# A change to a kernel

A Trainium2 kernel in Tile. Each change is traced through the code before it is run; then its result is given, and at the end why.

## The inputs

From the reference program:

~~~python
D_MODEL = 2048
BATCH = 1
SEQ = 256
DEPTH = 1
MLA_HEADS = 16
MLA_Q_LORA = 512
MLA_KV_LORA = 512
MLA_NOPE_DIM = 128
MLA_ROPE_DIM = 64
MLA_V_DIM = 128
ROPE_THETA = 10000.0
Q_BLOCK = 128
HGRN_HEADS = 16
HGRN_EXPAND = 128
HGRN_HEAD_DIM = D_MODEL // HGRN_HEADS
HGRN_CHUNK = 64
D_FF = 5632
MACARON_SCALE = 0.5
NORM_EPS = 1e-6
MLA_WIDTH = MLA_HEADS * MLA_V_DIM
HGRN_KEY_WIDTH = HGRN_HEADS * HGRN_EXPAND
HGRN_VAL_WIDTH = HGRN_HEADS * HGRN_HEAD_DIM
IN_SPLITS = (MLA_Q_LORA, MLA_KV_LORA, MLA_ROPE_DIM, HGRN_KEY_WIDTH, HGRN_KEY_WIDTH,
             HGRN_VAL_WIDTH, HGRN_VAL_WIDTH, D_MODEL, D_MODEL)
IN_COLS = 13376
kernel_name = "hybrid_mla_hgrn2_macaron_sandwich"
_drawn_inputs = setup_inputs
def setup_inputs(seed: int = 0) -> dict:
    key = jax.random.key(seed)
    ks = jax.random.split(key, 28)
    def w(k, shape, fan_in):
        return jax.random.normal(k, shape, jnp.float32) * (fan_in ** -0.5)
    def gain(k, shape):
        return 1.0 + 0.05 * jax.random.normal(k, shape, jnp.float32)
    x = jax.random.normal(ks[0], (BATCH, SEQ, D_MODEL), jnp.float32)
    offsets = jax.random.randint(ks[1], (BATCH, 1), 0, 4096, dtype=jnp.int32)
    positions = offsets + jnp.arange(SEQ, dtype=jnp.int32)[None, :]
    return {
        "x": x,
        "positions": positions,
        "ffn1_norm_pre": gain(ks[2], (DEPTH, D_MODEL)),
        "ffn1_w_gate": w(ks[3], (DEPTH, D_MODEL, D_FF), D_MODEL),
        "ffn1_w_up": w(ks[4], (DEPTH, D_MODEL, D_FF), D_MODEL),
        "ffn1_w_down": w(ks[5], (DEPTH, D_FF, D_MODEL), D_FF),
        "ffn1_norm_post": gain(ks[6], (DEPTH, D_MODEL)),
        "mix_norm_pre": gain(ks[7], (DEPTH, D_MODEL)),
        "w_in": w(ks[8], (DEPTH, D_MODEL, IN_COLS), D_MODEL),
        "mla_q_norm": gain(ks[9], (DEPTH, MLA_Q_LORA)),
        "mla_w_q_up": w(ks[10], (DEPTH, MLA_Q_LORA, MLA_HEADS * (MLA_NOPE_DIM + MLA_ROPE_DIM)), MLA_Q_LORA),
        "mla_kv_norm": gain(ks[11], (DEPTH, MLA_KV_LORA)),
        "mla_w_kv_up": w(ks[12], (DEPTH, MLA_KV_LORA, MLA_HEADS * (MLA_NOPE_DIM + MLA_V_DIM)), MLA_KV_LORA),
        "mla_w_o": w(ks[13], (DEPTH, MLA_WIDTH, D_MODEL), MLA_WIDTH),
        "hgrn_lb_logits": 0.5 * jax.random.normal(ks[14], (DEPTH + 1, HGRN_KEY_WIDTH), jnp.float32),
        "hgrn_out_norm": gain(ks[15], (DEPTH, HGRN_HEAD_DIM)),
        "hgrn_w_o": w(ks[16], (DEPTH, HGRN_VAL_WIDTH, D_MODEL), HGRN_VAL_WIDTH),
        "w_out": w(ks[17], (DEPTH, D_MODEL, D_MODEL), D_MODEL),
        "mix_norm_post": gain(ks[18], (DEPTH, D_MODEL)),
        "ffn2_norm_pre": gain(ks[19], (DEPTH, D_MODEL)),
        "ffn2_w_gate": w(ks[20], (DEPTH, D_MODEL, D_FF), D_MODEL),
        "ffn2_w_up": w(ks[21], (DEPTH, D_MODEL, D_FF), D_MODEL),
        "ffn2_w_down": w(ks[22], (DEPTH, D_FF, D_MODEL), D_FF),
        "ffn2_norm_post": gain(ks[23], (DEPTH, D_MODEL)),
    }
def setup_inputs(seed=0):
    import zlib
    import numpy as np
    out = dict(_drawn_inputs(seed))
    spreads = {}
    factors = {'mla_q_norm': 5.985,
     'mla_kv_norm': 3.943,
     'ffn2_norm_post': 3.655,
     'hgrn_lb_logits': 6.996,
     'hgrn_out_norm': 8.0}
    for name, (base, spread) in spreads.items():
        noise = np.random.default_rng([zlib.crc32(name.encode()), seed]).standard_normal(out[name].shape)
        drawn = base * np.exp(spread * noise) if base else spread * noise
        out[name] = __import__('jax').numpy.asarray(drawn.astype(out[name].dtype))
    for name, factor in factors.items():
        out[name] = (out[name] * factor).astype(out[name].dtype)
    return out
~~~

## The kernel

This version passes the check below.

~~~python
from contextlib import ExitStack
import numpy as np
import concourse.bass as bass
import concourse.tile as tile
from concourse import mybir
from concourse._compat import with_exitstack
F32 = mybir.dt.float32
F32R = mybir.dt.float32r
BF16 = mybir.dt.bfloat16
I32 = mybir.dt.int32
AF = mybir.ActivationFunctionType
ALU = mybir.AluOpType
AX = mybir.AxisListType
PSUM = bass.MemoryType.PSUM
DRAM = bass.MemoryType.DRAM
P = 128
T = 256
NT = 2
D = 2048
KD = D // P
FF = 5632
KF = FF // P
FF_N = 512
LORA = 512
KL = LORA // P
NH = 16
ROPE = 64
HALF = ROPE // 2
EPS = 1e-6
QK_SCALE = float(192 ** -0.5)
F_MIN = float(2.0 ** -31)
LEVELS = (8, 16, 32, 64)
TWO_PI = 2.0 * np.pi
MAGIC = 1.5 * 2.0 ** 23
def _two_pi_parts():
    parts, rest = [], TWO_PI
    for _ in range(4):
        step = 2.0 ** (np.floor(np.log2(rest)) - 11)
        c = np.floor(rest / step) * step
        parts.append(float(c))
        rest -= c
    parts.append(float(np.float32(rest)))
    return parts
class Ops:
    def __init__(self, ctx, tc, a):
        self.tc, self.nc, self.a = tc, tc.nc, a
        self.const = ctx.enter_context(tc.tile_pool(name="const", bufs=1))
        self.wp = ctx.enter_context(tc.tile_pool(name="wp", bufs=1))
        self.small = ctx.enter_context(tc.tile_pool(name="small", bufs=4))
        self.hp = ctx.enter_context(tc.tile_pool(name="hp", bufs=1))
        self.mm = ctx.enter_context(tc.tile_pool(name="mm", bufs=2, space=PSUM))
        self.tp = ctx.enter_context(tc.tile_pool(name="tp", bufs=2, space=PSUM))
        self.sp = ctx.enter_context(tc.tile_pool(name="sp", bufs=2, space=PSUM))
        self.dram = ctx.enter_context(tc.tile_pool(name="dram", bufs=1, space=DRAM))
        self.slots = KF // 4
        self.early = []
        self.mhalf = self.const.tile([P, 8], F32, name="mhalf")
        self.nc.vector.memset(self.mhalf, -0.5)
        self.ident = self.const.tile([P, P], F32, name="ident")
    def fetch(self, src):
        raw = self.wp.tile([P, 1024], F32, name="raw", bufs=4)
        self.nc.sync.dma_start(out=raw, in_=src)
        return raw
    def load_w(self, src, pool=None):
        nc = self.nc
        raw = self.early.pop(0) if self.early else self.fetch(src)
        if pool is None:
            hi = self.wp.tile([P, 1024], F32R, name="whi", bufs=4)
            lo = self.wp.tile([P, 1024], F32R, name="wlo", bufs=4)
        else:
            both = pool.tile([P, 2, 1024], F32R, name="wpair", tag="s8", bufs=self.slots)
            hi, lo = both[:, 0], both[:, 1]
        nc.scalar.copy(out=hi, in_=raw)
        nc.vector.tensor_tensor(out=lo, in0=raw, in1=hi.bitcast(F32), op=ALU.subtract)
        return hi, lo
    def gemm_t(self, w, act, kt):
        nc = self.nc
        ps = self.mm.tile([P, 2, 512], F32, name="mm")
        for g in range(kt // 4):
            hi, lo = self.load_w(w[g])
            for i in range(4):
                k = g * 4 + i
                for j in range(2):
                    c = slice(i * 256 + j * P, i * 256 + (j + 1) * P)
                    both = act(k)
                    if k == 0:
                        nc.tensor.matmul(ps[:, j], hi[:, c], both, start=True, stop=False)
                        nc.tensor.matmul(ps[:, j, 0:T], lo[:, c], both[:, 0], start=False, stop=False)
                    else:
                        nc.tensor.matmul(ps[:, j, 0:T], lo[:, c], both[:, 0], start=False, stop=False)
                        nc.tensor.matmul(ps[:, j], hi[:, c], both, start=False, stop=k == kt - 1)
        return ps
    def total(self, out, ps):
        self.nc.scalar.copy(out=out, in_=ps[:, :, T:512])
        self.nc.vector.tensor_tensor(out=out, in0=out, in1=ps[:, :, 0:T], op=ALU.add)
    def _tok(self, ps, hi, lo, act, k, kt, i, n, tt):
        nc = self.nc
        r, c, both, o = slice(tt * P, (tt + 1) * P), slice(i * n, (i + 1) * n), act(k), ps[tt][:, 0:n]
        nc.tensor.matmul(o, both[:, 0, r], hi[:, c], start=k == 0, stop=False)
        nc.tensor.matmul(o, both[:, 0, r], lo[:, c], start=False, stop=False)
        nc.tensor.matmul(o, both[:, 1, r], hi[:, c], start=False, stop=k == kt - 1)
    def gemm_n(self, w, act, kt, n=512, late=0, pool=None, own=0, between=None):
        kg = 1024 // n
        banks = self.mm.tile([P, 2, 512], F32, name="mm")
        ps = [banks[:, 0], self.mm.tile([P, 2, 512], F32, name="mm")[:, 1] if late else banks[:, 1]]
        held = []
        for g in range(kt // kg):
            hold = g * kg >= kt - late
            hi, lo = self.load_w(w[g], pool if hold and g * kg >= kt - late + own * kg else None)
            for i in range(kg):
                k = g * kg + i
                self._tok(ps, hi, lo, act, k, kt, i, n, 0)
                if hold:
                    held.append((hi, lo, k, i))
                else:
                    self._tok(ps, hi, lo, act, k, kt, i, n, 1)
        if between is not None:
            between(ps)
        for hi, lo, k, i in held:
            self._tok(ps, hi, lo, act, k, kt, i, n, 1)
        return ps if late else banks
    def split(self, dst_hi, dst_lo, src):
        self.nc.scalar.copy(out=dst_hi, in_=src)
        self.nc.vector.tensor_tensor(out=dst_lo, in0=src, in1=dst_hi.bitcast(F32), op=ALU.subtract)
    def square_sum(self, acc, src):
        junk = self.small.tile([P, 512], BF16, name="junk", bufs=1)
        self.nc.scalar.activation(out=junk[:, 0:src.shape[-1]], in_=src, func=AF.Square, accum_out=acc)
    def rstd_of(self, ssq, n, width, half=False):
        f = 4.0 if half else 1.0
        ms = self.small.tile([P, n], F32, name="ms")
        self.nc.vector.tensor_scalar(out=ms, in0=ssq, scalar1=f / width, scalar2=f * EPS, op0=ALU.mult, op1=ALU.add)
        r = self.small.tile([P, n], F32, name="rs")
        self.nc.gpsimd.tensor_tensor(out=r, in0=ms, in1=self.mhalf[:, 0:n], op=ALU.pow)
        return r
    def row_rstd(self, ssq, half=False):
        s = self.small.tile([P, 1], F32, name="sum4")
        self.nc.vector.tensor_reduce(out=s, in_=ssq, axis=AX.X, op=ALU.add)
        return self.rstd_of(s, 1, D, half)
    def ssq4(self):
        return self.small.tile([P, 4], F32, name="ssq4", bufs=8)
    def bcast(self, name, c):
        w = self.small.tile([P, 512], F32, name="wbc", bufs=4)
        self.nc.sync.dma_start(out=w, in_=self.a[name][:, c * 512:(c + 1) * 512].broadcast_to([P, 512]))
        return w
    def transposed(self, src, act, c, tt):
        pt = self.tp.tile([P, 4, P], F32, name="tp")
        for i in range(4):
            self.nc.tensor.transpose(out=pt[:, i], in_=src[:, i * P:(i + 1) * P], identity=self.ident)
        r = slice(tt * P, (tt + 1) * P)
        self.split(act[:, 0, c * 4:c * 4 + 4, r], act[:, 1, c * 4:c * 4 + 4, r], pt)
    def prenorm(self, x, ssq, wname, act, tt, ws=None):
        rstd = self.row_rstd(ssq)
        for c in range(4):
            w = ws[c] if ws else self.bcast(wname, c)
            xn = self.small.tile([P, 512], F32, name="xn", bufs=2)
            self.nc.vector.scalar_tensor_tensor(out=xn, in0=x[:, c * 512:(c + 1) * 512], scalar=rstd, in1=w,
                                                op0=ALU.mult, op1=ALU.mult)
            self.transposed(xn, act, c, tt)
    def weighted(self, ps, c, z, yssq, wname):
        self.square_sum(yssq[:, c:c + 1], ps)
        w = self.bcast(wname, c)
        self.nc.vector.tensor_tensor(out=z[:, c * 512:(c + 1) * 512], in0=ps, in1=w, op=ALU.mult)
    def residual(self, x, z, yssq, half, done):
        rstd = self.row_rstd(yssq, half)
        for c in range(4):
            cs = slice(c * 512, (c + 1) * 512)
            self.nc.vector.scalar_tensor_tensor(out=x[:, cs], in0=z[:, cs], scalar=rstd, in1=x[:, cs],
                                                op0=ALU.mult, op1=ALU.add)
            done(c, cs)
    def closing(self, w, act, kt, late, own, pool, post, half, x_src, x_dst, nxt):
        z = [pool.tile([P, D], F32, name=f"z{tt}") for tt in range(NT)]
        yssq = [self.ssq4() for _ in range(NT)]
        for c in range(3):
            ps = self.gemm_n(w[c], act, kt)
            for tt in range(NT):
                self.weighted(ps[:, tt], c, z[tt], yssq[tt], post)
        x = [pool.tile([P, D], F32, name="x", tag="s8", bufs=self.slots) for tt in range(NT)]
        for tt in range(NT):
            self.nc.sync.dma_start(out=x[tt], in_=x_src[tt])
        def end(ps, tt):
            self.weighted(ps[tt], 3, z[tt], yssq[tt], post)
            ssq = self.ssq4()
            def done(c, cs):
                if nxt[0]:
                    self.square_sum(ssq[:, c:c + 1], x[tt][:, cs])
                self.nc.sync.dma_start(out=x_dst[tt, :, cs], in_=x[tt][:, cs])
            self.residual(x[tt], z[tt], yssq[tt], half, done)
            if nxt[0]:
                self.prenorm(x[tt], ssq, nxt[0], nxt[1], tt)
        ps = self.gemm_n(w[3], act, kt, late=late, pool=pool, own=own, between=lambda ps: end(ps, 0))
        end(ps, 1)
@with_exitstack
def layer_kernel(ctx, tc, a, out):
    nc = tc.nc
    V, S, G = nc.vector, nc.scalar, nc.gpsimd
    ops = Ops(ctx, tc, a)
    x_mid = [ops.dram.tile([NT, P, D], F32, name=f"x_mid{i}") for i in range(2)]
    def operand(name):
        t = ops.hp.tile([P, 2, KD, T], F32R, name=name, tag="H")
        return t, lambda k: t[:, :, k, :]
    def ffn(n, act, fp, x_src, x_dst, nxt):
        at = [fp.tile([P, 2, 4, T], F32R, name="at", tag="s8", bufs=ops.slots) for _ in range(KF // 4)]
        wg, wu = a[f"ffn{n}_w_gate"], a[f"ffn{n}_w_up"]
        pg = ops.gemm_n(a[f"ffn{n}_w_gate0"], act, KD, late=KD, pool=fp, own=4)
        pu = ops.gemm_n(a[f"ffn{n}_w_up0"], act, KD, late=KD, pool=fp, own=4)
        for tt in range(NT):
            sg = ops.small.tile([P, 512], F32, name="xn", bufs=2)
            S.activation(out=sg, in_=pg[tt], func=AF.Silu)
            V.tensor_tensor(out=sg, in0=sg, in1=pu[tt], op=ALU.mult)
            ops.transposed(sg, at[0], 0, tt)
        for c in range((FF - FF_N) // 256):
            pg = ops.gemm_t(wg[c], act, KD)
            sg = fp.tile([P, 2, T], F32, name="sg", bufs=2)
            ops.total(sg, pg)
            S.activation(out=sg, in_=sg, func=AF.Silu)
            pu = ops.gemm_t(wu[c], act, KD)
            su = ops.small.tile([P, 2, T], F32, name="m", bufs=2)
            ops.total(su, pu)
            V.tensor_tensor(out=sg, in0=sg, in1=su, op=ALU.mult)
            k = FF_N // P + 2 * c
            t, i = at[k // 4], k % 4
            ops.split(t[:, 0, i:i + 2], t[:, 1, i:i + 2], sg)
        new = operand(f"after{n}") if nxt else (None, None)
        ops.closing(a[f"ffn{n}_w_down"], lambda k: at[k // 4][:, :, k % 4, :], KF, 16, 3, fp,
                    f"ffn{n}_norm_post", True, x_src, x_dst, (nxt, new[0]))
        return new
    def fpool(n):
        return tc.tile_pool(name=f"ffn{n}", bufs=1, reuse_waits="tile")
    with fpool(1) as fp:
        h1, act = operand("h1")
        x0 = [fp.tile([P, D], F32, name="x", tag="s8", bufs=ops.slots) for _ in range(NT)]
        ssq = [ops.ssq4() for _ in range(NT)]
        def load_x(tt):
            for c in range(4):
                cs = slice(c * 512, (c + 1) * 512)
                nc.sync.dma_start(out=x0[tt][:, cs], in_=a["x"][tt, :, cs])
        load_x(0)
        nc.sync.dma_start(out=ops.ident, in_=a["ident"])
        ws = [ops.bcast("ffn1_norm_pre", c) for c in range(4)]
        ops.early = [ops.fetch(a["ffn1_w_gate0"][g]) for g in range(2)]
        load_x(1)
        for tt in range(NT):
            for c in range(4):
                ops.square_sum(ssq[tt][:, c:c + 1], x0[tt][:, c * 512:(c + 1) * 512])
            ops.prenorm(x0[tt], ssq[tt], None, h1, tt, ws)
        hm, h = ffn(1, act, fp, a["x"], x_mid[0], "mix_norm_pre")
        c_q = ops.gemm_n(a["w_cq"][0], h, KD, late=KD, pool=fp, own=4)
    mix = ExitStack()
    mx = mix.enter_context(tc.tile_pool(name="mix", bufs=1, reuse_waits="tile"))
    ga = mx.tile([P, KD, T], F32, name="ga")
    def gate_a(c):
        pg = ops.gemm_t(a["w_ga"][c], h, KD)
        g = ga[:, 2 * c:2 * c + 2]
        ops.total(g, pg)
        S.activation(out=g, in_=g, func=AF.Sigmoid)
    def gate_b(c):
        pg = ops.gemm_t(a["w_gb"][c], h, KD)
        t = gbp.tile([P, 2, T], F32, name="gb", bufs=3)
        ops.total(t, pg)
        S.activation(out=t, in_=t, func=AF.Sigmoid)
        return t
    oa = mx.tile([P, 2, NH, T], F32R, name="oa", tag="o")
    with tc.tile_pool(name="mla", bufs=1, reuse_waits="tile") as mp:
        mla(ops, mp, c_q, hm, h, oa, gate_a)
    gate_a(6)
    gate_a(7)
    for c in range(8):
        py = ops.gemm_t(a["mla_w_o"][c], lambda k: oa[:, :, k, :], KD)
        m = ops.small.tile([P, 2, T], F32, name="m", bufs=2)
        ops.total(m, py)
        g = ga[:, 2 * c:2 * c + 2]
        G.tensor_tensor(out=g, in0=g, in1=m, op=ALU.mult)
    ob = mx.tile([P, 2, NH, T], F32R, name="ob", tag="o")
    gbp = mix.enter_context(tc.tile_pool(name="gbp", bufs=3, reuse_waits="tile"))
    with tc.tile_pool(name="hgrn", bufs=1, reuse_waits="tile") as gp:
        hgrn(ops, gp, h, ob)
    with tc.tile_pool(name="mg", bufs=1, side="right", reuse_waits="tile") as mgp:
        mg = mgp.tile([P, 2, KD, T], F32R, name="mg")
        gts = [gate_b(0), gate_b(1)]
        for c in range(8):
            if c < 6:
                gts.append(gate_b(c + 2))
            py = ops.gemm_t(a["hgrn_w_o"][c], lambda k: ob[:, :, k, :], KD)
            m = ops.small.tile([P, 2, T], F32, name="m", bufs=2)
            cs = slice(2 * c, 2 * c + 2)
            ops.total(m, py)
            G.tensor_tensor(out=m, in0=m, in1=gts[c], op=ALU.mult)
            G.tensor_tensor(out=m, in0=m, in1=ga[:, cs], op=ALU.add)
            ops.split(mg[:, 0, cs], mg[:, 1, cs], m)
        mix.close()
        h2, act = operand("h2")
        with tc.tile_pool(name="yp", bufs=1, reuse_waits="tile") as yp:
            ops.slots = 7
            ops.closing(a["w_out"], lambda k: mg[:, :, k, :], KD, 16, 3, yp, "mix_norm_post", False,
                        x_mid[0], x_mid[1], ("ffn2_norm_pre", h2))
    ops.slots = KF // 4
    with fpool(2) as fp:
        ffn(2, act, fp, x_mid[1], out, None)
def rope_tables(ops, pool):
    nc, a = ops.nc, ops.a
    V, S = nc.vector, nc.scalar
    pos_i = pool.tile([P, NT], I32, name="pos_i")
    nc.sync.dma_start(out=pos_i, in_=a["positions"])
    pos = pool.tile([P, NT], F32, name="pos")
    V.tensor_copy(out=pos, in_=pos_i)
    freq = pool.tile([P, HALF], F32, name="freq")
    nc.sync.dma_start(out=freq, in_=a["inv_freq"].broadcast_to([P, HALF]))
    n = NT * HALF
    ang = pool.tile([P, n], F32, name="ang")
    for tt in range(NT):
        V.tensor_scalar(out=ang[:, tt * HALF:(tt + 1) * HALF], in0=freq, scalar1=pos[:, tt:tt + 1],
                        scalar2=None, op0=ALU.mult)
    def nearest(dst, src, step):
        V.tensor_scalar(out=dst, in0=src, scalar1=MAGIC * step, scalar2=MAGIC * step, op0=ALU.add, op1=ALU.subtract)
    turns = pool.tile([P, n], F32, name="turns")
    parts = [pool.tile([P, n], F32, name=f"part{i}") for i in range(3)]
    for use in ((2, 1, 0), (0,)):
        V.tensor_scalar(out=turns, in0=ang, scalar1=1.0 / TWO_PI, scalar2=None, op0=ALU.mult)
        for i in use:
            nearest(parts[i], turns, 2.0 ** (10 * i))
            if i:
                V.tensor_tensor(out=turns, in0=turns, in1=parts[i], op=ALU.subtract)
        for c in _two_pi_parts():
            for i in use:
                V.scalar_tensor_tensor(out=ang, in0=parts[i], scalar=-c, in1=ang, op0=ALU.mult, op1=ALU.add)
    V.tensor_scalar(out=ang, in0=ang, scalar1=3.1415925, scalar2=-3.1415925, op0=ALU.min, op1=ALU.max)
    sin = pool.tile([P, NT, HALF], F32, name="sin")
    cos = pool.tile([P, NT, HALF], F32, name="cos")
    S.activation(out=sin.rearrange("p a b -> p (a b)"), in_=ang, func=AF.Sin)
    S.activation(out=turns, in_=ang, func=AF.Sin, scale=0.5)
    V.tensor_tensor(out=turns, in0=turns, in1=turns, op=ALU.mult)
    V.tensor_scalar(out=cos.rearrange("p a b -> p (a b)"), in0=turns, scalar1=-2.0, scalar2=1.0, op0=ALU.mult,
                    op1=ALU.add)
    return cos, sin
def mla(ops, mp, c_q, hm, h, oa, gate):
    nc, a, small, tp, sp, ident = ops.nc, ops.a, ops.small, ops.tp, ops.sp, ops.ident
    V, S, G = nc.vector, nc.scalar, nc.gpsimd
    def latent(ps, name, norm):
        w = ops.bcast(norm, 0)
        res = mp.tile([P, 2, KL, T], F32R, name=name)
        for tt in range(NT):
            ssq = small.tile([P, 1], F32, name="cssq")
            y = ps[tt] if isinstance(ps, list) else ps[:, tt]
            ops.square_sum(ssq, y)
            rstd = ops.rstd_of(ssq, 1, LORA)
            cn = small.tile([P, LORA], F32, name="xn", bufs=2)
            V.scalar_tensor_tensor(out=cn, in0=y, scalar=rstd, in1=w, op0=ALU.mult, op1=ALU.mult)
            ops.transposed(cn, res, 0, tt)
        return lambda k: res[:, :, k, :]
    def rope(dst, src, tt, n):
        s1, s2 = src[:, :, 0:HALF], src[:, :, HALF:ROPE]
        cb = cos[:, tt].unsqueeze(1).broadcast_to([P, n, HALF])
        sb = sin[:, tt].unsqueeze(1).broadcast_to([P, n, HALF])
        t1 = mp.tile([P, n, HALF], F32, name="rt", bufs=2)
        V.tensor_tensor(out=dst[:, :, 0:HALF], in0=s1, in1=cb, op=ALU.mult)
        V.tensor_tensor(out=t1, in0=s2, in1=sb, op=ALU.mult)
        G.tensor_tensor(out=dst[:, :, 0:HALF], in0=dst[:, :, 0:HALF], in1=t1, op=ALU.subtract)
        t2 = mp.tile([P, n, HALF], F32, name="rt", bufs=2)
        V.tensor_tensor(out=dst[:, :, HALF:ROPE], in0=s1, in1=sb, op=ALU.mult)
        V.tensor_tensor(out=t2, in0=s2, in1=cb, op=ALU.mult)
        G.tensor_tensor(out=dst[:, :, HALF:ROPE], in0=dst[:, :, HALF:ROPE], in1=t2, op=ALU.add)
    cos, sin = rope_tables(ops, mp)
    amask = mp.tile([P, 3, P], F32, name="amask")
    nc.sync.dma_start(out=amask, in_=a["amask"])
    cq = latent(c_q, "cqT", "mla_q_norm")
    ckv = latent(ops.gemm_n(a["w_ckv"][0], h, KD), "ckvT", "mla_kv_norm")
    hi, lo = ops.load_w(a["w_krope"][0])
    ps = ops.mm.tile([P, 2, 512], F32, name="mm")
    for k in range(KD):
        c = slice(k * ROPE, (k + 1) * ROPE)
        o = ps[0:ROPE, 0, 0:T]
        nc.tensor.matmul(o, hi[:, c], hm[:, 0, k, :], start=k == 0, stop=False)
        nc.tensor.matmul(o, hi[:, c], hm[:, 1, k, :], start=False, stop=False)
        nc.tensor.matmul(o, lo[:, c], hm[:, 0, k, :], start=False, stop=k == KD - 1)
    krt = mp.tile([ROPE, T], F32, name="krt")
    V.tensor_copy(out=krt, in_=ps[0:ROPE, 0, 0:T])
    gate(0)
    kr = mp.tile([P, NT, 2, ROPE], F32, name="kr")
    pt = tp.tile([P, 4, P], F32, name="tp")
    for tt in range(NT):
        nc.tensor.transpose(out=pt[:, tt, 0:ROPE], in_=krt[:, tt * P:(tt + 1) * P], identity=ident[0:ROPE, 0:ROPE])
    for tt in range(NT):
        rope(kr[:, tt, 0:1], pt[:, tt, 0:ROPE].unsqueeze(1), tt, 1)
        V.tensor_copy(out=kr[:, tt, 1], in_=kr[:, tt, 0])
    krT = mp.tile([P, T], F32, name="krT")
    pt = tp.tile([P, 4, P], F32, name="tp")
    for tt in range(NT):
        nc.tensor.transpose(out=pt[:, tt], in_=kr[:, tt].rearrange("p a b -> p (a b)"), identity=ident)
    V.tensor_copy(out=krT, in_=pt[:, 0:2].rearrange("p a b -> p (a b)"))
    qrT = mp.tile([P, NH // 2, T], F32, name="qrT")
    def q_rope(c):
        ps = ops.gemm_n(a["w_q_rope"][c], cq, KL)
        for tt in range(NT):
            qr = small.tile([P, 8, ROPE], F32, name="xn", bufs=2)
            rope(qr, ps[:, tt].rearrange("p (a b) -> p a b", b=ROPE), tt, 8)
            pt = tp.tile([P, 4, P], F32, name="tp")
            for i in range(4):
                nc.tensor.transpose(out=pt[:, i], in_=qr[:, 2 * i:2 * i + 2].rearrange("p a b -> p (a b)"),
                                    identity=ident)
            S.copy(out=qrT[:, 4 * c:4 * c + 4, tt * P:(tt + 1) * P], in_=pt)
    def heads_in(pair):
        qn = mp.tile([P, 2, T], F32, name="qn", bufs=3)
        ops.total(qn, ops.gemm_t(a["w_q_nope"][pair], cq, KL))
        kn = mp.tile([P, 2, T], F32, name="kn", bufs=3)
        ops.total(kn, ops.gemm_t(a["w_k_nope"][pair], ckv, KL))
        ps = ops.gemm_n(a["w_v"][pair], ckv, KL, n=256)
        v = mp.tile([P, NT, 256], F32, name="v", bufs=3)
        S.copy(out=v, in_=ps[:, :, 0:256])
        return pair, qn, kn, v
    def attend(pair, qn, kn, v):
        po = tp.tile([P, 2, T], F32, name="tp")
        for j in range(2):
            b = slice(j * ROPE, (j + 1) * ROPE)
            ps = sp.tile([P, 3, P], F32, name="sp")
            for qt in range(2):
                n = (qt + 1) * P
                q = slice(qt * P, (qt + 1) * P)
                o = ps[:, qt:qt + qt + 1].rearrange("p a b -> p (a b)")
                nc.tensor.matmul(o, qn[:, j, q], kn[:, j, 0:n], start=True, stop=False)
                nc.tensor.matmul(o, qrT[b, pair, q], krT[b, 0:n], start=False, stop=True)
            s = mp.tile([P, 3, P], F32, name="s", bufs=3)
            V.scalar_tensor_tensor(out=s, in0=ps, scalar=QK_SCALE, in1=amask, op0=ALU.mult, op1=ALU.add)
            neg = small.tile([P, 2], F32, name="neg")
            V.tensor_reduce(out=neg[:, 0:1], in_=s[:, 0], axis=AX.X, op=ALU.max)
            V.tensor_reduce(out=neg[:, 1:2], in_=s[:, 1:3].rearrange("p a b -> p (a b)"), axis=AX.X, op=ALU.max)
            V.tensor_scalar(out=neg, in0=neg, scalar1=-1.0, scalar2=None, op0=ALU.mult)
            den = small.tile([P, 2], F32, name="den")
            S.activation(out=s[:, 0], in_=s[:, 0], func=AF.Exp, bias=neg[:, 0:1], accum_out=den[:, 0:1])
            S.activation(out=s[:, 1:3], in_=s[:, 1:3], func=AF.Exp, bias=neg[:, 1:2], accum_out=den[:, 1:2])
            inv = small.tile([P, 2], F32, name="inv")
            V.reciprocal(out=inv, in_=den)
            V.tensor_scalar(out=s[:, 0], in0=s[:, 0], scalar1=inv[:, 0:1], scalar2=None, op0=ALU.mult)
            V.tensor_scalar(out=s[:, 1:3], in0=s[:, 1:3], scalar1=inv[:, 1:2], scalar2=None, op0=ALU.mult)
            pt = sp.tile([P, 3, P], F32, name="sp")
            for b3 in range(3):
                nc.tensor.transpose(out=pt[:, b3], in_=s[:, b3], identity=ident)
            pT = mp.tile([P, 3, P], F32, name="pT", bufs=2)
            S.copy(out=pT, in_=pt)
            hd = j * P
            nc.tensor.matmul(po[:, j], v[:, 0, hd:hd + P], pT[:, 0:2].rearrange("p a b -> p (a b)"),
                             start=True, stop=False)
            nc.tensor.matmul(po[:, j, P:T], v[:, 1, hd:hd + P], pT[:, 2], start=False, stop=True)
        ops.split(oa[:, 0, 2 * pair:2 * pair + 2], oa[:, 1, 2 * pair:2 * pair + 2], po)
    q_rope(0)
    nxt = heads_in(0)
    gate(1)
    q_rope(1)
    for pair in range(8):
        cur = nxt
        if pair < 7:
            nxt = heads_in(pair + 1)
        attend(*cur)
        if pair % 2 == 0:
            gate(2 + pair // 2)
def hgrn(ops, gp, h, ob):
    nc, a, small, tp, sp, ident = ops.nc, ops.a, ops.small, ops.tp, ops.sp, ops.ident
    V, S, G = nc.vector, nc.scalar, nc.gpsimd
    nlev = len(LEVELS) + 1
    masks = gp.tile([P, nlev, 2, P], I32, name="masks")
    nc.sync.dma_start(out=masks, in_=a["hmask"])
    onw = gp.tile([P, P], F32, name="onw")
    nc.sync.dma_start(out=onw, in_=a["hgrn_out_norm"].broadcast_to([P, P]))
    lg = gp.tile([P, 2, NH], F32, name="lg")
    nc.sync.dma_start(out=lg, in_=a["hgrn_lb_logits"])
    mxl = gp.tile([P, NH], F32, name="mxl")
    V.tensor_tensor(out=mxl, in0=lg[:, 0], in1=lg[:, 1], op=ALU.max)
    for i in range(2):
        V.tensor_tensor(out=lg[:, i], in0=lg[:, i], in1=mxl, op=ALU.subtract)
    S.activation(out=lg, in_=lg, func=AF.Exp)
    V.tensor_tensor(out=mxl, in0=lg[:, 0], in1=lg[:, 1], op=ALU.add)
    V.reciprocal(out=mxl, in_=mxl)
    lb = gp.tile([P, NH], F32, name="lb")
    V.tensor_tensor(out=lb, in0=lg[:, 0], in1=mxl, op=ALU.mult)
    lb1 = gp.tile([P, NH], F32, name="lb1")
    V.tensor_scalar(out=lb1, in0=lb, scalar1=-1.0, scalar2=1.0, op0=ALU.mult, op1=ALU.add)
    def pair_in(pr):
        tmp = lambda: gp.tile([P, 2, 2, P], F32, name="tmp", bufs=2)
        def total(t, ps):
            o = t.rearrange("p t j n -> p j t n")
            half = lambda s: ps[:, :, s * T:(s + 1) * T].rearrange("p j (t n) -> p j t n", n=P)
            S.copy(out=o, in_=half(1))
            V.tensor_tensor(out=o, in0=o, in1=half(0), op=ALU.add)
        q = gp.tile([P, 2, 2, P], F32, name="q", bufs=2)
        sg = tmp()
        total(q, ops.gemm_t(a["w_hq"][pr], h, KD))
        S.activation(out=sg, in_=q, func=AF.Sigmoid)
        V.tensor_tensor(out=q, in0=q, in1=sg, op=ALU.mult)
        f = gp.tile([P, 2, 2, P], F32, name="f", bufs=2)
        sf = tmp()
        total(sf, ops.gemm_t(a["w_hf"][pr], h, KD))
        S.activation(out=sf, in_=sf, func=AF.Sigmoid)
        for j in range(2):
            c = slice(2 * pr + j, 2 * pr + j + 1)
            G.tensor_scalar(out=f[:, :, j], in0=sf[:, :, j], scalar1=lb1[:, c], scalar2=lb[:, c], op0=ALU.mult,
                            op1=ALU.add)
        k = gp.tile([P, 2, 2, P], F32, name="k", bufs=2)
        G.tensor_scalar(out=k, in0=f, scalar1=-1.0, scalar2=1.0, op0=ALU.mult, op1=ALU.add)
        G.tensor_scalar(out=f, in0=f, scalar1=F_MIN, scalar2=None, op0=ALU.max)
        ps = ops.gemm_n(a["w_hi"][pr], h, KD, n=256)
        v = gp.tile([P, NT, 256], F32, name="hv", bufs=2)
        S.copy(out=v, in_=ps[:, :, 0:256])
        ps = ops.gemm_n(a["w_hg"][pr], h, KD, n=256)
        gt = gp.tile([P, NT, 256], F32, name="hg", bufs=2)
        S.activation(out=gt, in_=ps[:, :, 0:256], func=AF.Sigmoid)
        V.tensor_tensor(out=gt, in0=gt, in1=ps[:, :, 0:256], op=ALU.mult)
        gv = gt.rearrange("p t (c b) -> p (t c) b", b=P)
        G.tensor_tensor(out=gv, in0=gv, in1=onw.unsqueeze(1).broadcast_to([P, 4, P]), op=ALU.mult)
        return pr, q, f, k, v, gt
    def view(t, start, dims):
        return bass.AP(t.tensor, t.offset + start, [list(t.ap[0])] + [list(d) for d in dims])
    def scan(pr, q, f, k, v, gt):
        pre = f
        suf = gp.tile([P, 2, 2, P], F32, name="suf")
        sT = gp.tile([P, 2, 2, P], F32, name="sT", bufs=2)
        cT = gp.tile([P, 2, P], F32, name="cT", bufs=2)
        G.memset(sT, 0.0)
        G.memset(suf, 1.0)
        def part(t, n, early):
            a0, a1 = (0, n) if early else (n, 0)
            return view(t, a0, [[256 + a1 - a0, 2], [2 * n, 128 // n], [1, n]])
        def ends(t, n, early):
            a0, a1 = (n - 1, n) if early else (2 * n - 1, 0)
            return view(t, a0, [[256 + a1 - a0, 2], [2 * n, 128 // n], [0, n]])
        def halves(t, n, tt, early):
            off = n if early == bool(tt) else 0
            return view(t, 256 * tt + off, [[2 * n, 128 // n], [1, n]])
        def placed(t, n, tt, early):
            off = n if early == bool(tt) else 0
            return view(t, off, [[2 * n, 128 // n], [1, n]])
        def double(n):
            V.tensor_tensor(out=part(suf, n, True), in0=part(suf, n, True), in1=ends(pre, n, False), op=ALU.mult)
            V.tensor_tensor(out=part(pre, n, False), in0=part(pre, n, False), in1=ends(pre, n, True), op=ALU.mult)
        def pick(lev, ps):
            m = masks[:, lev].unsqueeze(2).broadcast_to([P, 2, 2, P])
            V.copy_predicated(sT, m, ps)
        double(1)
        double(2)
        A = gp.tile([P, 2, 2, P], F32, name="A8")
        B = gp.tile([P, 2, 2, P], F32, name="B8")
        inv = gp.tile([P, 2, 2, P], F32, name="inv")
        n = 4
        V.reciprocal(out=part(inv, n, True), in_=part(suf, n, True))
        V.reciprocal(out=part(inv, n, False), in_=part(pre, n, False))
        V.tensor_tensor(out=part(A, n, True), in0=part(q, n, True), in1=part(inv, n, True), op=ALU.mult)
        V.tensor_tensor(out=part(A, n, False), in0=part(q, n, False), in1=part(pre, n, False), op=ALU.mult)
        V.tensor_tensor(out=part(B, n, True), in0=part(k, n, True), in1=part(suf, n, True), op=ALU.mult)
        V.tensor_tensor(out=part(B, n, False), in0=part(k, n, False), in1=part(inv, n, False), op=ALU.mult)
        ps = sp.tile([P, 2, 2, P], F32, name="sp")
        for tt in range(NT):
            for j in range(2):
                nc.tensor.matmul(ps[:, tt, j], B[:, tt, j], A[:, tt, j], start=True, stop=True)
        pick(0, ps)
        double(4)
        for i, n in enumerate(LEVELS):
            A = gp.tile([P, 2, P], F32, name="A", bufs=3)
            B = gp.tile([P, 2, P], F32, name="B", bufs=3)
            for tt in range(NT):
                V.tensor_tensor(out=placed(A, n, tt, False), in0=halves(q, n, tt, False), in1=halves(pre, n, tt, False),
                                op=ALU.mult)
                V.tensor_tensor(out=placed(B, n, tt, True), in0=halves(k, n, tt, True), in1=halves(suf, n, tt, True),
                                op=ALU.mult)
            ps = sp.tile([P, 2, 2, P], F32, name="sp")
            for j in range(2):
                nc.tensor.matmul(ps[:, 0, j], B[:, j], A[:, j], start=True, stop=True)
            pick(i + 1, ps[:, 0:1].broadcast_to([P, 2, 2, P]))
            double(n)
        V.tensor_tensor(out=q[:, 1], in0=q[:, 1], in1=pre[:, 1], op=ALU.mult)
        V.tensor_tensor(out=k[:, 0], in0=k[:, 0], in1=suf[:, 0], op=ALU.mult)
        ps = sp.tile([P, 2, 2, P], F32, name="sp")
        for j in range(2):
            nc.tensor.matmul(ps[:, 0, j], k[:, 0, j], q[:, 1, j], start=True, stop=True)
        S.copy(out=cT, in_=ps[:, 0])
        po = tp.tile([P, 4, P], F32, name="tp")
        ssq = small.tile([P, 4], F32, name="ossq")
        for j in range(2):
            hs = slice(j * P, (j + 1) * P)
            nc.tensor.matmul(po[:, 2 * j], sT[:, 0, j], v[:, 0, hs], start=True, stop=True)
            nc.tensor.matmul(po[:, 2 * j + 1], sT[:, 1, j], v[:, 1, hs], start=True, stop=False)
            nc.tensor.matmul(po[:, 2 * j + 1], cT[:, j], v[:, 0, hs], start=False, stop=True)
        for u in range(4):
            ops.square_sum(ssq[:, u:u + 1], po[:, u])
        rstd = ops.rstd_of(ssq, 4, P)
        on = small.tile([P, 4, P], F32, name="xn", bufs=2)
        V.tensor_tensor(out=on, in0=po, in1=rstd.unsqueeze(2).broadcast_to([P, 4, P]), op=ALU.mult)
        for j in range(2):
            V.tensor_tensor(out=on[:, 2 * j:2 * j + 2], in0=on[:, 2 * j:2 * j + 2], in1=gt[:, :, j * P:(j + 1) * P],
                            op=ALU.mult)
        pt = tp.tile([P, 4, P], F32, name="tp")
        for u in range(4):
            nc.tensor.transpose(out=pt[:, u], in_=on[:, u], identity=ident)
        o = pt.rearrange("p (j t) b -> p j (t b)", j=2)
        ops.split(ob[:, 0, 2 * pr:2 * pr + 2], ob[:, 1, 2 * pr:2 * pr + 2], o)
    pend = None
    for pr in range(8):
        new = pair_in(pr)
        if pend is not None:
            scan(*pend)
        pend = new
    scan(*pend)
def _tiles(w, cols, group):
    k, c = w.shape
    return np.ascontiguousarray(
        w.reshape(k // (group * P), group, P, c // cols, cols).transpose(3, 0, 2, 1, 4)
    ).reshape(c // cols, k // (group * P), P, group * cols)
def _tokens(x):
    return np.concatenate([x[:P], x[P:][::-1]])
def _layout(i):
    i = {k: np.asarray(v) for k, v in i.items()}
    f = {}
    f["x"] = _tokens(i["x"].reshape(T, D)).reshape(NT, P, D)
    f["positions"] = _tokens(i["positions"].reshape(T)).reshape(NT, P).T.astype(np.int32, copy=False)
    for n in (1, 2):
        for u in ("gate", "up"):
            w = i[f"ffn{n}_w_{u}"][0]
            f[f"ffn{n}_w_{u}0"] = _tiles(w[:, :FF_N], 512, 2)[0]
            f[f"ffn{n}_w_{u}"] = _tiles(w[:, FF_N:], 256, 4)
        f[f"ffn{n}_w_down"] = _tiles(i[f"ffn{n}_w_down"][0], 512, 2)
        f[f"ffn{n}_norm_pre"] = i[f"ffn{n}_norm_pre"]
        f[f"ffn{n}_norm_post"] = i[f"ffn{n}_norm_post"]
    for name in ("mix_norm_pre", "mix_norm_post", "mla_q_norm", "mla_kv_norm", "hgrn_out_norm"):
        f[name] = i[name]
    w = i["w_in"][0]
    f["w_cq"] = _tiles(w[:, 0:512], 512, 2)
    f["w_ckv"] = _tiles(w[:, 512:1024], 512, 2)
    f["w_krope"] = _tiles(w[:, 1024:1088], ROPE, 16)[0]
    s = 1088
    for name in ("w_hq", "w_hf", "w_hi", "w_hg", "w_ga", "w_gb"):
        f[name] = _tiles(w[:, s:s + D], 256, 4)
        s += D
    qu = i["mla_w_q_up"][0].reshape(LORA, NH, 192)
    f["w_q_nope"] = _tiles(qu[:, :, :128].reshape(LORA, -1), 256, 4)
    f["w_q_rope"] = _tiles(qu[:, :, 128:].reshape(LORA, -1), 512, 2)
    ku = i["mla_w_kv_up"][0].reshape(LORA, NH, 256)
    f["w_k_nope"] = _tiles(ku[:, :, :128].reshape(LORA, -1), 256, 4)
    f["w_v"] = _tiles(ku[:, :, 128:].reshape(LORA, -1), 256, 4)
    f["mla_w_o"] = _tiles(i["mla_w_o"][0], 256, 4)
    f["hgrn_w_o"] = _tiles(i["hgrn_w_o"][0], 256, 4)
    f["w_out"] = _tiles(i["w_out"][0], 512, 2)
    f["hgrn_lb_logits"] = i["hgrn_lb_logits"].reshape(2, NH, P).transpose(2, 0, 1)
    f["ident"] = np.eye(P, dtype=np.float32)
    f["inv_freq"] = (10000.0 ** (-np.arange(HALF) / HALF)).astype(np.float32)[None]
    r, c = np.arange(P)[:, None], np.arange(P)[None]
    seen = lambda m: np.where(m, 0.0, -1e30).astype(np.float32)
    f["amask"] = np.stack([seen(c <= r), seen(c + r >= 0), seen(c >= r)], 1)
    m = [np.stack([(r // 8 == c // 8) & (r <= c), (r // 8 == c // 8) & (r >= c)], 1)]
    for n in LEVELS:
        same = (r // (2 * n) == c // (2 * n)) & (r // n != c // n)
        m.append(np.stack([same & (r < c), same & (r > c)], 1))
    f["hmask"] = np.stack(m, 1).astype(np.int32)
    return f
def kernel(**inputs):
    import concourse.bacc as bacc
    from concourse.bass_utils import run_bass_kernel_spmd
    nc = bacc.Bacc("TRN2", target_bir_lowering=False, num_devices=1)
    arrays, aps = {}, {}
    for name, arr in _layout(inputs).items():
        arr = np.ascontiguousarray(arr)
        arrays["in_" + name] = arr
        aps[name] = nc.dram_tensor("in_" + name, arr.shape, mybir.dt.from_np(arr.dtype), kind="ExternalInput").ap()
    out = nc.dram_tensor("out", (NT, P, D), F32, kind="ExternalOutput").ap()
    with tile.TileContext(nc) as tc:
        layer_kernel(tc, aps, out)
    r = run_bass_kernel_spmd(nc, [arrays], core_ids=[0])
    return _tokens(r.results[0]["out"].reshape(T, D)).reshape(1, T, D)
~~~

## The check

Each version is built for the chip and then run in the instruction-level simulator with its race detector on. The run must end, and the outputs must be finite and agree with the reference within bounds. A version can fail by a data race, a semaphore race, a deadlock, NaN or inf, wrong values, a read of memory that it has not written, or a refusal by the build. The simulator fills memory that was never written with NaN and refuses most reads of bytes that still belong to an earlier tile. Tile gives a tile its slot at its first write; tiles of one tag take their slots in the order in which the code first writes them, while other ready work may be reordered; a deadlock over slots is found when the kernel is built.

## Change 1, to the kernel above

~~~diff
--- before.py
+++ after.py
@@ -30,6 +30,8 @@
 QK_SCALE = float(192 ** -0.5)
 F_MIN = float(2.0 ** -31)
 LEVELS = (8, 16, 32, 64)
+AHEAD = 400
+HOOK = 0.7
 TWO_PI = 2.0 * np.pi
 MAGIC = 1.5 * 2.0 ** 23
 def _two_pi_parts():
@@ -99,7 +101,7 @@
         nc.tensor.matmul(o, both[:, 0, r], hi[:, c], start=k == 0, stop=False)
         nc.tensor.matmul(o, both[:, 0, r], lo[:, c], start=False, stop=False)
         nc.tensor.matmul(o, both[:, 1, r], hi[:, c], start=False, stop=k == kt - 1)
-    def gemm_n(self, w, act, kt, n=512, late=0, pool=None, own=0, between=None):
+    def gemm_n(self, w, act, kt, n=512, late=0, pool=None, own=0, hooks=()):
         kg = 1024 // n
         banks = self.mm.tile([P, 2, 512], F32, name="mm")
         ps = [banks[:, 0], self.mm.tile([P, 2, 512], F32, name="mm")[:, 1] if late else banks[:, 1]]
@@ -114,10 +116,13 @@
                     held.append((hi, lo, k, i))
                 else:
                     self._tok(ps, hi, lo, act, k, kt, i, n, 1)
-        if between is not None:
-            between(ps)
-        for hi, lo, k, i in held:
+        hooks = list(hooks)
+        for m, (hi, lo, k, i) in enumerate(held):
+            while hooks and m >= hooks[0][0] * len(held):
+                hooks.pop(0)[1](ps)
             self._tok(ps, hi, lo, act, k, kt, i, n, 1)
+        for _, hook in hooks:
+            hook(ps)
         return ps if late else banks
     def split(self, dst_hi, dst_lo, src):
         self.nc.scalar.copy(out=dst_hi, in_=src)
@@ -147,14 +152,19 @@
         for i in range(4):
             self.nc.tensor.transpose(out=pt[:, i], in_=src[:, i * P:(i + 1) * P], identity=self.ident)
         r = slice(tt * P, (tt + 1) * P)
-        self.split(act[:, 0, c * 4:c * 4 + 4, r], act[:, 1, c * 4:c * 4 + 4, r], pt)
+        with self.ahead():
+            self.split(act[:, 0, c * 4:c * 4 + 4, r], act[:, 1, c * 4:c * 4 + 4, r], pt)
+    def ahead(self):
+        return self.tc.high_priority(AHEAD)
     def prenorm(self, x, ssq, wname, act, tt, ws=None):
-        rstd = self.row_rstd(ssq)
+        with self.ahead():
+            rstd = self.row_rstd(ssq)
         for c in range(4):
-            w = ws[c] if ws else self.bcast(wname, c)
-            xn = self.small.tile([P, 512], F32, name="xn", bufs=2)
-            self.nc.vector.scalar_tensor_tensor(out=xn, in0=x[:, c * 512:(c + 1) * 512], scalar=rstd, in1=w,
-                                                op0=ALU.mult, op1=ALU.mult)
+            with self.ahead():
+                w = ws[c] if ws else self.bcast(wname, c)
+                xn = self.small.tile([P, 512], F32, name="xn", bufs=2)
+                self.nc.vector.scalar_tensor_tensor(out=xn, in0=x[:, c * 512:(c + 1) * 512], scalar=rstd, in1=w,
+                                                    op0=ALU.mult, op1=ALU.mult)
             self.transposed(xn, act, c, tt)
     def weighted(self, ps, c, z, yssq, wname):
         self.square_sum(yssq[:, c:c + 1], ps)
@@ -185,10 +195,12 @@
                     self.square_sum(ssq[:, c:c + 1], x[tt][:, cs])
                 self.nc.sync.dma_start(out=x_dst[tt, :, cs], in_=x[tt][:, cs])
             self.residual(x[tt], z[tt], yssq[tt], half, done)
-            if nxt[0]:
-                self.prenorm(x[tt], ssq, nxt[0], nxt[1], tt)
-        ps = self.gemm_n(w[3], act, kt, late=late, pool=pool, own=own, between=lambda ps: end(ps, 0))
+            ends.append(lambda _: self.prenorm(x[tt], ssq, nxt[0], nxt[1], tt) if nxt[0] else None)
+        ends = []
+        ps = self.gemm_n(w[3], act, kt, late=late, pool=pool, own=own,
+                         hooks=[(0, lambda ps: end(ps, 0)), (HOOK, lambda ps: ends[0](ps))])
         end(ps, 1)
+        return [(0.2, ends[1])]
 @with_exitstack
 def layer_kernel(ctx, tc, a, out):
     nc = tc.nc
@@ -198,10 +210,10 @@
     def operand(name):
         t = ops.hp.tile([P, 2, KD, T], F32R, name=name, tag="H")
         return t, lambda k: t[:, :, k, :]
-    def ffn(n, act, fp, x_src, x_dst, nxt):
+    def ffn(n, act, fp, x_src, x_dst, nxt, hooks=()):
         at = [fp.tile([P, 2, 4, T], F32R, name="at", tag="s8", bufs=ops.slots) for _ in range(KF // 4)]
         wg, wu = a[f"ffn{n}_w_gate"], a[f"ffn{n}_w_up"]
-        pg = ops.gemm_n(a[f"ffn{n}_w_gate0"], act, KD, late=KD, pool=fp, own=4)
+        pg = ops.gemm_n(a[f"ffn{n}_w_gate0"], act, KD, late=KD, pool=fp, own=4, hooks=hooks)
         pu = ops.gemm_n(a[f"ffn{n}_w_up0"], act, KD, late=KD, pool=fp, own=4)
         for tt in range(NT):
             sg = ops.small.tile([P, 512], F32, name="xn", bufs=2)
@@ -221,9 +233,9 @@
             t, i = at[k // 4], k % 4
             ops.split(t[:, 0, i:i + 2], t[:, 1, i:i + 2], sg)
         new = operand(f"after{n}") if nxt else (None, None)
-        ops.closing(a[f"ffn{n}_w_down"], lambda k: at[k // 4][:, :, k % 4, :], KF, 16, 3, fp,
+        hooks = ops.closing(a[f"ffn{n}_w_down"], lambda k: at[k // 4][:, :, k % 4, :], KF, 16, 3, fp,
                     f"ffn{n}_norm_post", True, x_src, x_dst, (nxt, new[0]))
-        return new
+        return *new, hooks
     def fpool(n):
         return tc.tile_pool(name=f"ffn{n}", bufs=1, reuse_waits="tile")
     with fpool(1) as fp:
@@ -243,8 +255,8 @@
             for c in range(4):
                 ops.square_sum(ssq[tt][:, c:c + 1], x0[tt][:, c * 512:(c + 1) * 512])
             ops.prenorm(x0[tt], ssq[tt], None, h1, tt, ws)
-        hm, h = ffn(1, act, fp, a["x"], x_mid[0], "mix_norm_pre")
-        c_q = ops.gemm_n(a["w_cq"][0], h, KD, late=KD, pool=fp, own=4)
+        hm, h, hooks = ffn(1, act, fp, a["x"], x_mid[0], "mix_norm_pre")
+        c_q = ops.gemm_n(a["w_cq"][0], h, KD, late=KD, pool=fp, own=4, hooks=hooks)
     mix = ExitStack()
     mx = mix.enter_context(tc.tile_pool(name="mix", bufs=1, reuse_waits="tile"))
     ga = mx.tile([P, KD, T], F32, name="ga")
@@ -291,11 +303,11 @@
         h2, act = operand("h2")
         with tc.tile_pool(name="yp", bufs=1, reuse_waits="tile") as yp:
             ops.slots = 7
-            ops.closing(a["w_out"], lambda k: mg[:, :, k, :], KD, 16, 3, yp, "mix_norm_post", False,
+            hooks = ops.closing(a["w_out"], lambda k: mg[:, :, k, :], KD, 16, 3, yp, "mix_norm_post", False,
                         x_mid[0], x_mid[1], ("ffn2_norm_pre", h2))
     ops.slots = KF // 4
     with fpool(2) as fp:
-        ffn(2, act, fp, x_mid[1], out, None)
+        ffn(2, act, fp, x_mid[1], out, None, hooks)
 def rope_tables(ops, pool):
     nc, a = ops.nc, ops.a
     V, S = nc.vector, nc.scalar
@@ -382,11 +394,14 @@
     for tt in range(NT):
         rope(kr[:, tt, 0:1], pt[:, tt, 0:ROPE].unsqueeze(1), tt, 1)
         V.tensor_copy(out=kr[:, tt, 1], in_=kr[:, tt, 0])
-    krT = mp.tile([P, T], F32, name="krT")
+    krT = mp.tile([P, 2, T], F32, name="krT")
+    G.memset(krT, 0.0)
     pt = tp.tile([P, 4, P], F32, name="tp")
     for tt in range(NT):
         nc.tensor.transpose(out=pt[:, tt], in_=kr[:, tt].rearrange("p a b -> p (a b)"), identity=ident)
-    V.tensor_copy(out=krT, in_=pt[:, 0:2].rearrange("p a b -> p (a b)"))
+    for j in range(2):
+        b = slice(j * ROPE, (j + 1) * ROPE)
+        V.tensor_copy(out=krT[b, j], in_=pt[b, 0:2].rearrange("p a b -> p (a b)"))
     qrT = mp.tile([P, NH // 2, T], F32, name="qrT")
     def q_rope(c):
         ps = ops.gemm_n(a["w_q_rope"][c], cq, KL)
@@ -410,14 +425,13 @@
     def attend(pair, qn, kn, v):
         po = tp.tile([P, 2, T], F32, name="tp")
         for j in range(2):
-            b = slice(j * ROPE, (j + 1) * ROPE)
             ps = sp.tile([P, 3, P], F32, name="sp")
             for qt in range(2):
                 n = (qt + 1) * P
                 q = slice(qt * P, (qt + 1) * P)
                 o = ps[:, qt:qt + qt + 1].rearrange("p a b -> p (a b)")
                 nc.tensor.matmul(o, qn[:, j, q], kn[:, j, 0:n], start=True, stop=False)
-                nc.tensor.matmul(o, qrT[b, pair, q], krT[b, 0:n], start=False, stop=True)
+                nc.tensor.matmul(o, qrT[:, pair, q], krT[:, j, 0:n], start=False, stop=True)
             s = mp.tile([P, 3, P], F32, name="s", bufs=3)
             V.scalar_tensor_tensor(out=s, in0=ps, scalar=QK_SCALE, in1=amask, op0=ALU.mult, op1=ALU.add)
             neg = small.tile([P, 2], F32, name="neg")
@@ -455,7 +469,7 @@
 def hgrn(ops, gp, h, ob):
     nc, a, small, tp, sp, ident = ops.nc, ops.a, ops.small, ops.tp, ops.sp, ops.ident
     V, S, G = nc.vector, nc.scalar, nc.gpsimd
-    nlev = len(LEVELS) + 1
+    nlev = 1 + sum(n < 32 for n in LEVELS)
     masks = gp.tile([P, nlev, 2, P], I32, name="masks")
     nc.sync.dma_start(out=masks, in_=a["hmask"])
     onw = gp.tile([P, P], F32, name="onw")
@@ -528,7 +542,7 @@
             off = n if early == bool(tt) else 0
             return view(t, off, [[2 * n, 128 // n], [1, n]])
         def double(n):
-            V.tensor_tensor(out=part(suf, n, True), in0=part(suf, n, True), in1=ends(pre, n, False), op=ALU.mult)
+            G.tensor_tensor(out=part(suf, n, True), in0=part(suf, n, True), in1=ends(pre, n, False), op=ALU.mult)
             V.tensor_tensor(out=part(pre, n, False), in0=part(pre, n, False), in1=ends(pre, n, True), op=ALU.mult)
         def pick(lev, ps):
             m = masks[:, lev].unsqueeze(2).broadcast_to([P, 2, 2, P])
@@ -562,7 +576,13 @@
             ps = sp.tile([P, 2, 2, P], F32, name="sp")
             for j in range(2):
                 nc.tensor.matmul(ps[:, 0, j], B[:, j], A[:, j], start=True, stop=True)
-            pick(i + 1, ps[:, 0:1].broadcast_to([P, 2, 2, P]))
+            if n < 32:
+                pick(i + 1, ps[:, 0:1].broadcast_to([P, 2, 2, P]))
+            else:
+                for b0 in range(0, P, 2 * n):
+                    first, second = slice(b0, b0 + n), slice(b0 + n, b0 + 2 * n)
+                    S.copy(out=sT[first, 0, :, second], in_=ps[first, 0, :, second])
+                    S.copy(out=sT[second, 1, :, first], in_=ps[second, 0, :, first])
             double(n)
         V.tensor_tensor(out=q[:, 1], in0=q[:, 1], in1=pre[:, 1], op=ALU.mult)
         V.tensor_tensor(out=k[:, 0], in0=k[:, 0], in1=suf[:, 0], op=ALU.mult)
@@ -643,7 +663,7 @@
     seen = lambda m: np.where(m, 0.0, -1e30).astype(np.float32)
     f["amask"] = np.stack([seen(c <= r), seen(c + r >= 0), seen(c >= r)], 1)
     m = [np.stack([(r // 8 == c // 8) & (r <= c), (r // 8 == c // 8) & (r >= c)], 1)]
-    for n in LEVELS:
+    for n in (n for n in LEVELS if n < 32):
         same = (r // (2 * n) == c // (2 * n)) & (r // n != c // n)
         m.append(np.stack([same & (r < c), same & (r > c)], 1))
     f["hmask"] = np.stack(m, 1).astype(np.int32)
~~~

### Trace

1. Hunks in order.
- Constants `AHEAD = 400`, `HOOK = 0.7`.
- `gemm_n`: `between` becomes `hooks`, run inside the loop over `held`; touches PSUM tag "mm" and whatever a hook touches.
- `transposed`, `prenorm`: splits, rstd and scaling go under `high_priority`; tags "xn", "wbc", "tp", "H".
- `closing`: `prenorm` leaves `end` and becomes a hook; tt=0 runs at 0.7 of the held loop, tt=1 is returned as `[(0.2, ends[1])]`.
- `ffn`, `layer_kernel`: returned hooks go to the `w_cq` product and to ffn2's `gate0` product.
- `mla`: `krT` becomes [P, 2, T], zeroed; the rope matmul contracts over 128 partitions.
- `hgrn`: masks shrink from 5 levels to 3; `suf` doubling moves to GpSimd; levels 32 and 64 use ScalarE copies.
- `_layout`: `hmask` is built for n < 32 only.

2. `krT`. `G.memset(krT, 0.0)` covers both j. Copies then write `krT[0:64, 0]` and `krT[64:128, 1]` from the same partitions of `pt`. `qrT[:, pair, q]` holds head j=0 on rows 0:64 and j=1 on rows 64:128, since `qr[:, 2*i:2*i+2]` is transposed in pairs. For j=0, rows 64:128 meet zeros; for j=1, rows 0:64 do. The products equal the old ones. The memset and copies overlap on two engines, but they access a tracked tile, so they are ordered. GpSimd touches SBUF only. `krT` grows by 1 KiB per partition, while the mask shrink belongs to a different pool; that growth is small.

3. `hgrn` masks. `nlev = 1 + sum(n < 32 ...)` over (8, 16, 32, 64) is 3. `hmask` stacks one base level plus n=8 and n=16, also 3, so the DMA shape agrees. `pick(0)`, `pick(1)` and `pick(2)` are the only calls left.

4. Levels 32 and 64. At n=32, b0=0: `first` = 0:32, `second` = 32:64. The old mask for tt=0 was same block, other half, r < c: rows `first`, columns `second`. For tt=1 it was r > c: rows `second`, columns `first`. Both copies match. b0=64 gives 64:96 and 96:128; n=64 gives 0:64 and 64:128. Starts are multiples of 32. The source `ps[first, 0, :, second]` was written by the two matmuls over all 128 partitions, and ScalarE may read PSUM. `sT` was zeroed, and the copied blocks are disjoint from the other levels' blocks.

5. `double` on GpSimd. `G.tensor_tensor(out=part(suf...), in1=ends(pre...))` reads late-half ends of `pre`; the following VectorE line rewrites late-half `pre`. That is a write after read across engines, and the generated semaphores order it from the access patterns. `suf` and `f` are SBUF. The values are unchanged.

6. Hook mechanics in `closing`. `ends = []` is bound before the calls. The down product has kt=44, kg=2, late=16, so `held` has 16 entries, k=28 to 43. At m=0, `0 >= 0` runs `end(ps, 0)`, which appends `ends[0]`. The next threshold is 0.7*16 = 11.2, so m=12 runs `prenorm` for tt=0. `end(ps, 1)` appends `ends[1]`, whose closure keeps its own `tt`=1 and `ssq`. The returned hook writes columns 128:256 of operand "after1". Python names resolve; `return *new, hooks` gives three values, and ffn2 ignores them.

7. Where does the returned hook run, and does any reader of those columns precede it? The consumer is `gemm_n(a["w_cq"][0], h, KD, late=KD, pool=fp, own=4, hooks=hooks)`. Here kt=16, kg=2, late=16: `hold = g * kg >= 0` is true for all 8 groups, so the first loop issues only tt=0 products and `held` gets k=0 to 15.
- m=0: test `0 >= 0.2*16 = 3.2` is false. `_tok(ps, hi, lo, act, 0, kt, 0, n, 1)` runs, with `r = slice(128, 256)`, and reads `both[:, 0, r]` and `both[:, 1, r]`.
- m=1, 2, 3: false again; k=1, 2, 3 are read the same way.
- m=4: `4 >= 3.2` is true; `ends[1]` runs `prenorm(x[1], ...)`, whose `transposed` first writes `act[:, 0, 0:4, 128:256]` for c=0, then the others.
- m=5 to 15: data are present.
So 4 contraction tiles times 3 matmuls read columns 128:256 of k=0..3 before any line has written them.

8. Could `high_priority(400)` move the writes ahead of those reads? Dependencies are recorded in code order. With the matmuls coded first, the pair is a write after read: the split at c=0 must wait for the matmuls of m=0..3. Priority only chooses among ready work, so it cannot invert this edge. Nor does another writer exist: `prenorm` for tt=0 writes only `r = slice(0, 128)`.

9. What do those bytes hold? "after1" and "h1" share `tag="H"` in `hp` with bufs=1. The new tile takes the slot at its first write, the tt=0 split. Its columns 128:256 still carry h1's bytes, finite but of the earlier tile. The simulator refuses exactly such a read. If the refusal were absent, c_q for the second token half would mix four stale contraction tiles and be wrong.

10. The second use, ffn2 `gate0`, has the same arithmetic: kt=16, 16 held entries, hook at m=4, reads of h2 columns 128:256 at m=0..3. It also reads `x[1]` from pool "yp" after that `with` block has closed, while `fpool(2)` is already writing. Whether the builder refuses this, or holds reuse until the last access, is not shown by the printed lines. The s8 pairs of `gate0` may overlay x[1]'s bytes, so a slot wait there is possible but not established.

11. Slots in the first use. x[1] keeps one of 11 "s8" slots until m=4, and the `w_cq` product needs 4 pairs; the five down pairs and x[0] are released before then. "whi"/"wlo" carry groups 0..3 in 4 buffers. "mm" uses its two tiles, 4 banks, and `transposed` uses "tp". No cycle appears here.

12. Weighing. The premature read of step 7 holds on every schedule and is met first at the `w_cq` product. The closed-pool read of step 10 could bring a build refusal or a slot deadlock, but only on unseen builder behaviour. The `mla` and `hgrn` edits close. The forecast is a refused read of another tile's bytes in operand "after1".

Verdict before the run: it reads memory that it has not written, or goes out of bounds (chance of passing: 3 in 100).

### Result

The version read memory that it had not written, or went out of bounds.

~~~text
RuntimeError: Attempt to read data for sbuf tensor after1_4283 (id: 612) accessed memory that's potentially conflicting with
  - h1_86 (line 211, id: 8)
~~~

## Trying a fix

Step 7 found this fault. In the message, `after1_4283` (id 612) is the tile behind `h`, and `h1_86` (id 8) is the earlier tile of tag "H". The threshold 0.2 admits tt=1 reads at m=0..3 before `ends[1]` writes; 0 mends both consumers.

~~~diff
--- before.py
+++ after.py
@@ -201,5 +201,5 @@
                          hooks=[(0, lambda ps: end(ps, 0)), (HOOK, lambda ps: ends[0](ps))])
         end(ps, 1)
-        return [(0.2, ends[1])]
+        return [(0, ends[1])]
 @with_exitstack
 def layer_kernel(ctx, tc, a, out):
~~~

At m=0 the test `0 >= 0` holds, so the second-half `prenorm` is recorded before every tt=1 product, for `w_cq` and for ffn2's `gate0`. The s8 count is unchanged. The remaining risk is x[1] of "yp", read after that pool's block while ffn2's weight pairs may overlay it. The failing version already built with that access, which favours its waits being satisfiable, but its simulation stopped earlier, so a refused read there remains possible. Chance of passing: 77 in 100.

The patched version passed the check.

The pass confirms that firing the returned hook at m=0 removes the refused read, and the check finds no later fault behind it; the patched version was not run on a chip. The patch cures the fault in both consumers. It gives up only the four held trips meant to run ahead of the second-half `prenorm`, which still sits inside the next product. `HOOK` needs no change, since `ends[0]` fills an operand that the down product does not read.

## Why change 1 failed

The rule comes from how Tile records accesses in coded order: a read coded before the write is not held for it, and the later write waits for the read. The checker adds its refusal of bytes that still belong to an earlier tile. Before the change `end(ps, 1)` ran `prenorm` inside `closing`, ahead of any consumer. A chip would be harmed (not run): the write waits for those reads, so c_q would use h1 data.

The trace in hindsight. The forecast was right. Steps 7, 8 and 9 decided it and hold: the trip at which the hook fires, the order that priority cannot invert, and whose bytes are read. Step 10 left a second doubt open as builder behaviour: `ends[1]` reads `x[1]` after "yp" closes. The patched version still does this, before the first held trip of ffn2's `gate0`, and passed, so the check finds neither a refusal nor a deadlock there. Step 10's other half, the early reads of h2, has the same arithmetic and is gone from the patched version; the failing run names only "after1".

To carry over. When a producer is deferred into a hook inside its consumer's loop, compute the trip at which the hook fires and list which slices the earlier trips read, because Tile orders accesses by the code and priority cannot put a write ahead of reads coded before it.
